# A change to a kernel

A Trainium2 kernel in Tile. Each change is traced through the code before it is run; then its result is given, and at the end why.

## The inputs

From the reference program:

~~~python
D_MODEL = 1024
BATCH = 1
SEQ = 512
DEPTH = 1
CHUNK = 64
LEFT_CHUNKS = 8
BAND = LEFT_CHUNKS + 1
N_HEADS = 16
HEAD_DIM = 64
D_ATTN = N_HEADS * HEAD_DIM
MAX_REL = 128
D_RNN = D_MODEL
N_RG_BLOCKS = 16
RG_BLOCK = D_RNN // N_RG_BLOCKS
CONV_W = 4
RG_C = 8.0
D_FF = ((8 * D_MODEL // 3 + 255) // 256) * 256
IN_COLS = 3 * D_ATTN + 2 * D_RNN + 2 * D_MODEL
EPS = 1e-6
NEG_INF = -1e30
kernel_name = "hybrid_chunked_attn_rglru_gated_block"
_drawn_inputs = setup_inputs
def setup_inputs(seed: int = 0) -> dict:
    key = jax.random.key(seed)
    ks = jax.random.split(key, 20)
    L = DEPTH
    def nrm(k, shape, fan_in):
        return jax.random.normal(k, shape, jnp.float32) * (fan_in ** -0.5)
    x = jax.random.normal(ks[0], (BATCH, SEQ, D_MODEL), jnp.float32)
    norm_mix_g = 1.0 + 0.05 * jax.random.normal(ks[1], (L, D_MODEL), jnp.float32)
    w_in = nrm(ks[2], (L, D_MODEL, IN_COLS), D_MODEL)
    b_merge = 0.01 * jax.random.normal(ks[3], (L, 2 * D_MODEL), jnp.float32)
    rel_table = 0.5 * jax.random.normal(ks[4], (L, N_HEADS, 2 * MAX_REL + 1), jnp.float32)
    w_attn_out = nrm(ks[5], (L, D_ATTN, D_MODEL), D_ATTN)
    conv_w = nrm(ks[6], (L, CONV_W, D_RNN), CONV_W)
    conv_b = 0.01 * jax.random.normal(ks[7], (L, D_RNN), jnp.float32)
    w_rg_r = nrm(ks[8], (L, N_RG_BLOCKS, RG_BLOCK, RG_BLOCK), RG_BLOCK)
    b_rg_r = 0.01 * jax.random.normal(ks[9], (L, D_RNN), jnp.float32)
    w_rg_i = nrm(ks[10], (L, N_RG_BLOCKS, RG_BLOCK, RG_BLOCK), RG_BLOCK)
    b_rg_i = 0.01 * jax.random.normal(ks[11], (L, D_RNN), jnp.float32)
    u = jax.random.uniform(ks[12], (L, D_RNN), jnp.float32, 0.9, 0.999)
    a0 = u ** (1.0 / RG_C)
    rg_lambda = jnp.log(a0) - jnp.log1p(-a0)
    w_rnn_out = nrm(ks[13], (L, D_RNN, D_MODEL), D_RNN)
    w_o = nrm(ks[14], (L, D_MODEL, D_MODEL), D_MODEL)
    norm_ffn_g = 1.0 + 0.05 * jax.random.normal(ks[15], (L, D_MODEL), jnp.float32)
    w_ffn_in = nrm(ks[16], (L, D_MODEL, 2 * D_FF), D_MODEL)
    w_ffn_out = nrm(ks[17], (L, D_FF, D_MODEL), D_FF)
    final_norm_g = 1.0 + 0.05 * jax.random.normal(ks[18], (D_MODEL,), jnp.float32)
    return {"x": x, "norm_mix_g": norm_mix_g, "w_in": w_in, "b_merge": b_merge,
            "rel_table": rel_table, "w_attn_out": w_attn_out, "conv_w": conv_w,
            "conv_b": conv_b, "w_rg_r": w_rg_r, "b_rg_r": b_rg_r, "w_rg_i": w_rg_i,
            "b_rg_i": b_rg_i, "rg_lambda": rg_lambda, "w_rnn_out": w_rnn_out, "w_o": w_o,
            "norm_ffn_g": norm_ffn_g, "w_ffn_in": w_ffn_in, "w_ffn_out": w_ffn_out,
            "final_norm_g": final_norm_g}
def setup_inputs(seed=0):
    import zlib
    import numpy as np
    out = dict(_drawn_inputs(seed))
    spreads = {}
    factors = {'norm_mix_g': 2.9,
     'b_merge': 25.827,
     'conv_b': 3.199,
     'b_rg_r': 38.212,
     'b_rg_i': 34.542,
     'norm_ffn_g': 4.39}
    for name, (base, spread) in spreads.items():
        noise = np.random.default_rng([zlib.crc32(name.encode()), seed]).standard_normal(out[name].shape)
        drawn = base * np.exp(spread * noise) if base else spread * noise
        out[name] = __import__('jax').numpy.asarray(drawn.astype(out[name].dtype))
    for name, factor in factors.items():
        out[name] = (out[name] * factor).astype(out[name].dtype)
    return out
~~~

## The kernel

This version passes the check below. Parts that the changes do not touch are left out, as marked.

~~~python
from contextlib import ExitStack
import concourse.bass as bass
import concourse.tile as tile
from concourse import mybir
from concourse._compat import with_exitstack
from concourse.masks import make_identity
F32 = mybir.dt.float32
F32R = mybir.dt.float32r
AF = mybir.ActivationFunctionType
ALU = mybir.AluOpType
PSUM = bass.MemoryType.PSUM
P = 128
D = 1024
S = 512
# ... lines 15 to 26 left out
V_CW, V_CB, V_BR, V_BI, V_LAM, V_BM, V_GF = 0, 32, 40, 48, 56, 64, 80
NV = 88
CW = 256
@with_exitstack
def block_kernel(ctx: ExitStack, tc: tile.TileContext, x, norm_mix_g, w_in, b_merge, rel_table,
# ... lines 32 to 34 left out
    pe, dve, act, pool, sp = nc.tensor, nc.vector, nc.scalar, nc.gpsimd, nc.sync
    def pool_of(name, bufs=1, side="left"):
        return tc.tile_pool(name=name, bufs=bufs, side=side, reuse_waits="tile")
    def opened(name, bufs=1, side="left"):
# ... lines 39 to 44 left out
    wp = ctx.enter_context(pool_of("wp", 2))
# ... lines 46 to 52 left out
    ps = ctx.enter_context(tc.tile_pool(name="ps", bufs=2, space=PSUM, reuse_waits="tile"))
    rg_stack = ExitStack()
    rgp = rg_stack.enter_context(tc.tile_pool(name="rg", bufs=1, space=PSUM, reuse_waits="tile"))
    dr = ctx.enter_context(tc.tile_pool(name="dr", bufs=1, space=bass.MemoryType.DRAM))
    def f(ap):
        return ap.bitcast(F32)
    def mm_tile(name, tag="mm"):
        return ps.tile([P, S], F32, tag=tag, bufs=4 if tag == "mm" else 2, name=name)
# ... lines 61 to 69 left out
    def cols(src, col, width=CW):
        return (src, col, width)
    chunks = []
    index = {}
    strassen = [f"f{w}{j}" for j in range(0, FT, 2) for w in "gu"]
    ahead_names = strassen[:4]
    def plan(name, *parts, rows=0, kts=KT):
        index[name] = len(chunks)
# ... lines 78 to 91 left out
        for at, n in ((6, 0), (7, 2), (7, 4), (7, 6)):
# ... lines 93 to 99 left out
    units = (2, 3), (4, 5), (6, 7), (8, 9), (1, 10)
    made = []
# ... lines 102 to 104 left out
    def load(name, k):
        _, parts, rows, kts = chunks[index[name]]
        wide = sum(width for *_, width in parts)
        n = min(4 * CW // wide, kts - k)
        at = rows + k * P
        pl, bufs = wp, 3
        if name in strassen and name[0] == "f":
            loads[0] += 1
            pl, bufs = (room[0], 1) if loads[0] % 4 == 0 else (wp, 3)
        raw = pl.tile([P, n, wide], F32, tag="raw", bufs=bufs, name=f"raw_{name}_{k}")
        to = 0
        for src, col, width in parts:
# ... lines 117 to 120 left out
    slots, loads = [0], [0]
# ... lines 122 to 125 left out
    def weight_sums(name):
# ... lines 127 to 132 left out
        a11, a21, a12, a22 = blocks_of()
        s21, s34 = (sums_room.tile([P, 2, 4, P], F32, tag=tag, bufs=1, name=f"{tag}_{name}")
                    for tag in ("s21", "s34"))
        s2, s1, s3, s4 = of_sums(s21, s34)
# ... lines 137 to 142 left out
        for group in ((("a11", a11), ("a12", a12)), (("s2", s2), ("s1", s1)), (("s3", s3), ("s4", s4)), (("a22", a22),)):
            pl, tag, bufs = sc, "a22", 2
            if len(group) == 2:
                slots[0] += 1
                pl, tag, bufs = (sums_room, "whl", 1) if slots[0] % 5 == 1 else (wp, "whl", 4)
# ... lines 148 to 156 left out
    def prefetch(n):
        while len(made) < min(n, len(chunks), index.get(barrier[0], len(chunks))):
# ... lines 159 to 165 left out
            for k in range(0, kts, step):
# ... lines 167 to 169 left out
                raw = raws.pop((name, k))
                if (name, k) in homes:
                    pl, tag, bufs, each = homes[name, k]
# ... lines 173 to 177 left out
                hl = wp.tile([P, 2, n_, wide], F32R, tag="whl", bufs=4, name=f"whl_{name}_{k}")
                if len(made) == 0 and k:
                    act.activation(hl[:, 0], raw[:], AF.Copy)
                    pool.tensor_sub(hl[:, 1], raw[:], f(hl[:, 0]))
                else:
                    split(hl[:, 0], hl[:, 1], raw[:])
                tiles.extend((hl, n) for n in range(n_))
            made.append(lambda part, k, at, tiles=tiles: tiles[k][0][:, part, tiles[k][1], at])
    def weights(name, ahead=1):
        prefetch(index[name] + 1 + ahead)
        return made[index[name]]
    def project(o, whl, c, xs, lo=0, hi=S):
        n = len(xs)
        for k in range(n):
            at = slice(c * P, (c + 1) * P)
            mm3(o[:, lo:hi], whl(0, k, at), whl(1, k, at),
                xs[k][:, 0, lo:hi], xs[k][:, 1, lo:hi], k == 0, k == n - 1)
    def right_side(blk_at, sums):
        out = {f"b{kh + 1}{half + 1}": lambda part, k, kh=kh, half=half: blk_at(kh, half, part, k)
               for kh in range(2) for half in range(2)}
        out.update({f"t{i + 1}": lambda part, k, i=i: sums[i][:, part, k] for i in range(4)})
        return out
    def product(o, w, b, start):
        for k in range(4):
            mm3(o, w[:, 0, k], w[:, 1, k], b(0, k), b(1, k), start and k == 0, k == 3, parts=True)
    def block_product(name, i, right, c):
        w = weights(name)
        p = ps.tile([P, 256], F32, tag="mm", bufs=4, name=f"p_{name}")
        q = (ss, ps)[i % 2].tile([P, 2, 256], F32, tag="st"[i % 2], bufs=2, name=f"q_{name}")
        a, b = (tg_.tile([P, 2, 256], F32, tag="tg", name=f"keep{n}_{name}") for n in "ab")
        def keep(o, src):
            act.activation(o, src, AF.Copy)
        product(p[:], w["a11"], right["b11"], True)
        keep(a[:, 0], p[:])
        product(q[:, 0], w["a12"], right["b21"], True)
        product(p[:], w["s2"], right["t2"], False)
        keep(a[:, 1], p[:])
        product(q[:, 1], w["s1"], right["t1"], True)
        keep(b[:, 0], q[:, 1])
        product(p[:], w["s3"], right["t3"], False)
        keep(b[:, 1], p[:])
        product(q[:, 1], w["s4"], right["b22"], False)
        dve.tensor_add(c[:, 3], b[:, 0], b[:, 1])
        dve.tensor_add(c[:, 0:2], q[:], a[:])
        product(p[:], w["a22"], right["t4"], False)
        keep(c[:, 2], p[:])
    xt = [nm.tile([P, D], F32, name=f"x{t}") for t in range(NT)]
    for t in range(2):
        sp.dma_start(out=xt[t][:], in_=x[t * P:(t + 1) * P, :])
    idle = tg_.tile([P, S], mybir.dt.bfloat16, tag="tg", name="idle")
    dve.memset(idle[:], 0.0)
    busy = ps.tile([P, S], F32, tag="mm", bufs=4, name="busy")
    for _ in range(16):
# ... lines 231 to 241 left out
    for t in range(2, NT):
        sp.dma_start(out=xt[t][:], in_=x[t * P:(t + 1) * P, :])
    load("gr0", 0)
    wrg_raw = nm.tile([P, 8, P], F32, name="wrg_raw")
    for n, w in enumerate((w_rg_r, w_rg_i)):
        pairs = w.rearrange("(t two) d e -> two d t e", two=2)
        for e in range(2):
            at = slice(HD * (n ^ e), HD * (n ^ e) + HD)
            sp.dma_start(out=wrg_raw[e * HD:e * HD + HD, :, at], in_=pairs[e])
    vr = nm.tile([NV, P], F32, name="vr")
    sp.dma_start(out=vr[V_CW:V_CW + 32, :], in_=conv_w.rearrange("w (t p) -> (w t) p", p=P))
    for at, vec, n in ((V_CB, conv_b, 8), (V_BR, b_rg_r, 8), (V_BI, b_rg_i, 8), (V_LAM, rg_lambda, 8), (V_BM, b_merge, 16),
                       (V_GF, norm_ffn_g, 8)):
        sp.dma_start(out=vr[at:at + n, :], in_=vec.rearrange("(t p) -> t p", p=P))
# ... lines 256 to 263 left out
    def scaled(pl, src, ssq, name, t):
        rs = rstd(ssq[t], f"{name}{t}")
        xsc = pl.tile([P, D], F32, tag="xs", bufs=2, name=f"xs_{name}{t}")
        dve.tensor_scalar(xsc[:], src[t][:], rs[:, 0:1], None, ALU.mult)
        return xsc, rs
    def turned(xs, jp, g, dst, half, name, whole_of=None):
        pt = ps.tile([P, 2, 256], F32, tag="t", bufs=2, name=f"pt_{name}{half}_{jp}")
        for i in range(2):
            for j in range(2):
                pe.transpose(pt[:, j, i * P:(i + 1) * P], xs[i][:, (jp + j) * P:(jp + j + 1) * P], ident[:])
        for j in range(2):
            jj = jp + j
            hi, lo = dst(jj, 0, half), dst(jj, 1, half)
            if hi is not None:
                act.activation(hi, pt[:, j], AF.Identity, scale=g[:, jj:jj + 1])
                dve.scalar_tensor_tensor(lo, pt[:, j], g[:, jj:jj + 1], f(hi), ALU.mult, ALU.subtract)
            if whole_of and j == 0:
                act.activation(whole_of(jj, half), pt[:, j], AF.Identity, scale=g[:, jj:jj + 1])
            elif whole_of:
                dve.tensor_scalar(whole_of(jj, half), pt[:, j], g[:, jj:jj + 1], None, ALU.mult)
    def norm_half(pl, src, ssq, g, dst, half, name):
        xs = [scaled(pl, src, ssq, name, 2 * half + i)[0] for i in range(2)]
        for jp in range(0, KT, 2):
            turned(xs, jp, g, dst, half, name)
    def features(pl, tag, name):
        t = pl.tile([P, KT, 2, S], F32R, tag=tag, name=name)
# ... lines 290 to 296 left out
    gm_p = ps.tile([P, S], F32, tag="t", bufs=2, name="gm_p")
# ... lines 298 to 307 left out
    def first_half(name):
        whl = weights(name, 0)
        for c in range(2):
            first[name, c] = mm_tile(f"po_{name}_{c}")
            project(first[name, c], whl, c, xnT, 0, 256)
# ... lines 313 to 317 left out
    vp = ps.tile([P, S], F32, tag="t", bufs=2, name="vp")
# ... lines 319 to 324 left out
    for to, of in ((slice(0, HD), slice(HD, P)), (slice(HD, P), slice(0, HD))):
        dve.tensor_copy(hb[to, 32:40], hb[of, 8:16])
    gf = vc[:, V_GF:V_GF + 8]
# ... lines 328 to 332 left out
    def bias_tile(h):
        b = aw.tile([P, S], F32, tag="bias", bufs=2, name=f"bias{h}")
        src = ext_d[h:h + 1, 0:S]
        band = bass.AP(tensor=src.tensor, offset=src.offset, ap=[[1, P], [1, S]])
# ... lines 337 to 340 left out
    def softplus_neg():
# ... lines 342 to 352 left out
        s2 = cp.tile([P, 8], F32, name="sp_s2")
        pool.tensor_mul(s2[:], s[:], s[:])
        poly = cp.tile([P, 8], F32, name="sp_p")
        pool.tensor_scalar(poly[:], s2[:], 1.0 / 17, 1.0 / 15, ALU.mult, ALU.add)
        for c in (13, 11, 9, 7, 5, 3):
            pool.tensor_mul(poly[:], poly[:], s2[:])
            pool.tensor_scalar(poly[:], poly[:], 1.0 / c, None, ALU.add)
        pool.tensor_mul(poly[:], poly[:], s2[:])
# ... lines 361 to 398 left out
    def rnn_gates(j, xc, xch, g):
        pos = rgp.tile([P, 2, S], F32, tag="rg", bufs=1, name=f"rg{j}")
        with tc.manual_schedule(engines={mybir.EngineType.PE}):
            for i, (w, x_) in enumerate(((0, 1), (0, 0), (1, 0))):
# ... lines 403 to 405 left out
        tr, ti = (rw.tile([P, S], F32, tag=f"gt{n}", bufs=(2, 3)[n], name=f"gt{j}_{n}") for n in range(2))
# ... lines 407 to 421 left out
    def big(n, shape, dtype, name):
        return rnp.tile(shape, dtype, tag=f"big{n}", bufs=1, name=name)
    def rnn_scan(j, u, a, ti, g):
# ... lines 425 to 427 left out
        if j % 2 == 0:
            rnn_pairs.append(big(j // 2, [P, 2, 2, S], F32R, f"rnn{j}"))
# ... lines 430 to 433 left out
    rnn = []
    rnn_pairs = []
    held = []
# ... lines 437 to 442 left out
    def tile_of(name, c, tag="mm", ahead=1):
        whl = weights(name, ahead)
        if (name, c) in first:
            po = first[name, c]
            project(po, whl, c, xnT, 256, S)
        else:
            po = mm_tile(f"po_{name}_{c}", tag)
            project(po, whl, c, xnT)
# ... lines 451 to 456 left out
    def drams(name):
        return [dr.tile([P, 2, S], F32, name=f"{name}_{n}") for n in range(4)]
    sums_d = [drams(f"sums{u}") for u in range(len(units))]
# ... lines 460 to 464 left out
    def fo_block(i, cc):
        return square(w_ffn_out, i, cc)
# ... lines 467 to 469 left out
    def spill(w, unit, to, r, pinned=False):
        for n in range(4):
            in_order(sp.dma_start(out=r[n], in_=square(w, unit[n // 2], n % 2)), pinned)
        b11, b12, b21, b22 = r
        for out_, i, a_, b_ in ((b11, 0, b12, b11), (b12, 2, b22, b12), (b22, 1, b22, b11), (b21, 3, b21, b22)):
            yield
            late = pinned and w is w_ffn_out
            in_order((pool if late else dve).tensor_sub(out_, a_, b_), late)
            if out_ is not b11:
                sp.dma_start(out=to[i][:], in_=out_)
            if out_ is b22:
                sp.dma_start(out=to[0][:], in_=b11)
# ... lines 482 to 484 left out
    def spill_of(w, u, pl, tag, bufs):
        name, unit, to = {id(w_v): ("v", units_v, sums_v), id(w_o): ("o", units_o, sums_o)}.get(id(w), ("f", units, sums_d))
        r = [pl.tile([P, 2, S], F32, tag=tag, bufs=bufs, name=f"spill{name}{u}_{n}")[:] for n in range(4)]
        return spill(w, unit[u], to[u], r, w is w_o)
    first_sums = {name: [dr.tile([P, 2, 4, P], F32, name=f"sums_{name}_{n}") for n in range(2)] for name in ahead_names}
    def spill_in(name, at):
        col = chunks[index[name]][1][0][1]
        both = big(at, [P, 2, 4, CW], F32, f"spill_{name}")
        r = [both[:, n] for n in range(2)]
        for n in range(2):
            in_order(sp.dma_start(out=r[n], in_=w_ffn_in[n * S:(n + 1) * S, col:col + CW].rearrange("(k p) e -> p k e", p=P)), True)
        s2, s3, s4, s1 = (r[n][:, :, i * P:(i + 1) * P] for n in range(2) for i in range(2))
        yield
        in_order(pool.tensor_add(s1, s3, s1), True)
        pool.tensor_sub(s3, s2, s3)
        yield
        in_order(pool.tensor_sub(s2, s1, s2), True)
        pool.tensor_sub(s4, s4, s2)
        for to, of in zip(first_sums[name], ((s2, s1), (s3, s4))):
            for i in range(2):
                sp.dma_start(out=to[:, i], in_=of[i])
    def at_once(steps):
        for _ in steps:
# ... lines 508 to 510 left out
    for j in range(0, KT, 2):
        if j >= 4:
            at_once(spill_of(w_v, j // 2 - 2, early, "spill", 4))
        for c in range(2):
            conv[j + c] = rnn_conv(j + c, tile_of(f"xr{j}", c, ahead=2))
        for c in range(2):
            po = tile_of(f"gr{j}", c, "mm" if j == 0 else "t")
# ... lines 518 to 522 left out
    ss = ctx.enter_context(tc.tile_pool(name="ss", bufs=2, space=PSUM, reuse_waits="tile"))
# ... lines 524 to 530 left out
    def q_tile(pr):
# ... lines 532 to 534 left out
        for e in range(2):
            own, other = halves(e)
            src = backwards(po[own, :])
            act.activation(blocks(q[own, e]), src, AF.Copy, scale=0.125)
            dve.scalar_tensor_tensor(blocks(q[other, e]), src, 0.125, blocks(f(q[own, e])), ALU.mult, ALU.subtract)
        qk[pr] = [q]
    def k_tile(pr):
        po = mm_tile(f"po_k{pr}")
        project(po, weights(f"qk{pr}"), 1, xnT)
        kh = qk_pool(pr).tile([P, 2, S], F32R, tag="qk", bufs=3, name=f"kh{pr}")
        kl = qk_pool(pr).tile([P, 2, S], F32R, tag="qk", bufs=3, name=f"kl{pr}")
        for e in range(2):
            own, other = halves(e)
            act.activation(kh[own, e], po[own, :], AF.Copy)
            dve.tensor_sub(kl[own, e], po[own, :], f(kh[own, e]))
            pool.tensor_copy(kh[other, e], kh[own, e])
            pool.tensor_copy(kl[other, e], kl[own, e])
        qk[pr] += [kh, kl]
# ... lines 553 to 558 left out
    aw_stack, aw = opened("aw", 2, "right")
# ... lines 560 to 562 left out
    def scores(h):
        pr, e = divmod(h, 2)
        q, kh, kl = qk[pr]
# ... lines 566 to 574 left out
        prob = [aw2.tile([P, (qb + 1) * P], F32, tag=f"p{qb}", name=f"p{h}_{qb}") for qb in range(NT)]
        banks = [ss.tile([P, S], F32, tag="s", bufs=2, name=f"s{h}_{i}") for i in range(2)] + [mm_tile(f"s{h}_2")]
        scs = [banks[0][:, 0:P], banks[0][:, P:3 * P], banks[1][:, 0:3 * P], banks[2][:]]
        for qb in range(NT):
            w = (qb + 1) * P
            qs = q[:, e, qb * P:(qb + 1) * P]
            pe.matmul(scs[qb], qs, kh[:, e, 0:w], start=True, stop=False)
# ... lines 582 to 596 left out
    def transposed(h, prob):
        pp = [aw2.tile([P, 2, S], F32R, tag="pt", bufs=4, name=f"pp{h}_{i}") for i in range(3)]
        pt = [mm_tile(f"pT{h}_{i}", ("t", "t", "mm")[i]) for i in range(3)]
# ... lines 600 to 603 left out
        for i, n in enumerate((512, 384, 384)):
# ... lines 605 to 626 left out
    def output():
# ... lines 628 to 630 left out
        if pr % 2 == 0:
            aT_pairs.append(big(pr // 2, [P, 2, 2, S], F32R, f"aT{pr}"))
# ... lines 633 to 649 left out
    sources = {"b11": (0, 0), "b21": (1, 0), "b22": (1, 1), "t1": 0, "t2": 1, "t3": 2, "t4": 3}
    wv, xv32, xv = {}, {}, {}
    def wv_part(name, u):
        n = sources[name]
        raw = wp.tile([P, 2, S], F32, tag="raw", bufs=3, name=f"raw_v{name}_{u}")
        sp.dma_start(out=raw[:], in_=sums_v[u][n][:] if name[0] == "t" else square(w_v, units_v[u][n[0]], n[1]))
        hl = wp.tile([P, 2, 2, S], F32R, tag="whl", bufs=4, name=f"whl_v{name}_{u}")
        split_pair(hl, raw[:])
# ... lines 658 to 661 left out
    def xn_block(which, part):
        i, j = int(which[0]) - 1, int(which[1]) - 1
        return f(xnT_all[:, 4 * j:4 * j + 4, part, (lo_half, hi_half)[i]])
    def xv_sum(name):
# ... lines 666 to 668 left out
        if name in ("s1", "s3"):
            (first_, a_), (then, b_) = (("add", "21"), ("add", "22")) if name == "s1" else (("add", "11"), ("sub", "21"))
# ... lines 671 to 673 left out
        elif name == "s2":
            dve.tensor_sub(o, xv32["s1"][:], xn_block("11", 0))
            dve.tensor_sub(o, o, xn_block("11", 1))
        else:
            dve.tensor_sub(o, xn_block("12", 0), xv32["s2"][:])
            dve.tensor_add(o, o, xn_block("12", 1))
    def xv_split(n, name):
        o = xv[name] = big(n, [P, 2, 4, 256], F32R, f"xv_{name}")
# ... lines 682 to 697 left out
    def v_of(gr, t):
        v = aw.tile([P, 4, 4, HD], F32R, tag="v", bufs=8, name=f"v{gr}_{t}")
# ... lines 700 to 702 left out
    def v_keep(gr, t, bank):
        at = gr, t // 2
        if at not in kept:
            kept[at] = aw.tile([P, 2, S], F32, tag="qk", bufs=3, name=f"kept{gr}_{t}")
        act.activation(kept[at][:, t % 2], bank[:], AF.Copy)
    def v_split(gr, t, src):
        v = v_of(gr, t)
        split(v[:, :, 0::3], v[:, :, 1:3], by_heads(src))
# ... lines 711 to 714 left out
    for j in range(KT):
        if j in (1, 3):
            at_once(spill_of(w_o, j // 2, aw, "v", 8))
        if j in (4, 5, 6, 7):
            xv_sum(("s1", "s2", "s4", "s3")[j - 4])
        if j == 6:
            blocks_v("b11")
        if j == 7:
            blocks_v("b21")
# ... lines 724 to 726 left out
    with tc.manual_schedule(engines={mybir.EngineType.PE}):
        chain, second = ([mm_tile(f"pv_{tag}{i}", tag) for i in range(2)] for tag in ("mm", "t"))
        fifth = [ss.tile([P, S], F32, tag="s", bufs=2, name=f"pv_s{i}") for i in range(2)]
        for n, name in enumerate(("s1", "s2", "s4", "s3")):
            if n < 2:
                xv_split(n, name)
        v_multiply("a11", "b11", chain, True)
        for i in range(2):
            v_keep(0, i, chain[i])
        blocks_v("t1")
        v_multiply("a12", "b21", second, True)
        for i in range(2):
            v_finish(0, i, second[i])
        blocks_v("t2")
        xv_split(2, "s4")
        v_multiply("s1", "t1", fifth, True)
        for i in range(2):
            v_keep(1, 2 + i, fifth[i])
        blocks_v("b22")
        xv_split(3, "s3")
        v_multiply("s2", "t2", chain, False)
        for i in range(2):
            v_keep(1, i, chain[i])
        blocks_v("t3")
        v_multiply("s4", "b22", fifth, False)
        for i in range(2):
            v_finish(1, i, fifth[i])
        blocks_v("t4")
        v_multiply("s3", "t3", chain, False, (0,))
        v_finish(1, 2, chain[0])
        prob = scores(0)
        v_multiply("s3", "t3", chain, False, (1,))
        v_finish(1, 3, chain[1])
        weights("qk1", 0)
# ... lines 761 to 775 stand in the diff
                project_all(before)
                weigh(h, pp)
                project_all(after)
    output()
    aw2_stack.close()
    wo_stack, wop = opened("wo", 4)
    mT_all, mT = features(xnp, "xn", "mT")
    wo = {}
    def wo_part(name, src):
        raw = wp.tile([P, 2, S], F32, tag="raw", bufs=3, name=f"raw_{name}")
        sp.dma_start(out=raw[:], in_=src)
        u = int(name[-1])
        if name[:-2] in ("b22", "t1"):
            pl, tag, bufs = (aw, "v", 8) if name[0] == "b" else ((qkp, aw)[u], "qk", 3)
            hi, lo = (pl.tile([P, 2, S], F32R, tag=tag, bufs=bufs, name=f"whl_{name}_{part}") for part in ("hi", "lo"))
            split(hi[:], lo[:], raw[:])
            wo[name] = (hi, lo)
            return
        pl = wp if name[:-2] == "t2" else wop
        hl = pl.tile([P, 2, 2, S], F32R, tag="whl", bufs=4, name=f"whl_{name}")
        split_pair(hl, raw[:])
        wo[name] = (hl[:, 0], hl[:, 1])
    def blocks_wo(name):
        n = sources[name]
        for u in range(2):
            wo_part(f"{name}_{u}", sums_o[u][n][:] if name[0] == "t" else square(w_o, units_o[u][n[0]], n[1]))
    def m_at(tile_, at):
        return mT_all[:, 2 * tile_:2 * tile_ + 2, :, at]
    def m32(which, u):
        half, tile_ = int(which[0]) - 1, int(which[1]) - 1
        return za_tiles[2 * u + tile_][:, :, (lo_half, hi_half)[half]]
    def m_sum(name, u):
        op, out, a, b = {"s1": (dve.tensor_add, "22", "21", "22"), "s2": (dve.tensor_sub, "22", "22", "11"),
                         "s4": (dve.tensor_sub, "12", "12", "22"), "s3": (dve.tensor_sub, "21", "11", "21")}[name]
        op(m32(out, u), m32(a, u), m32(b, u))
    homes_m = {"a11": (0, lo_half), "a12": (1, lo_half), "a22": (1, hi_half), "s1": (0, hi_half), "s2": (0, lo_half),
               "s4": (1, lo_half), "s3": (0, hi_half)}
    m_parts = {(name, u): m_at(2 * u + i, at) for name, (i, at) in homes_m.items() for u in range(2)}
    def m_split(name, u):
        o = m_parts[name, u]
        split(o[:, :, 0], o[:, :, 1], m32({"s1": "22", "s2": "22", "s4": "12", "s3": "21"}[name], u))
    for j in range(KT):
        if j in (1, 2, 3, 5):
            blocks_wo(("b11", "b21", "b22", 0, "t1")[j - 1])
        py = mm_tile(f"po_ya{j}")
# ... lines 821 to 823 left out
        at = lo_half if j % 4 < 2 else slice(0, S)
# ... lines 825 to 827 left out
        if j % 4 == 3:
            m_sum("s1", j // 4)
            m_split("s1", j // 4)
            for name in ("s2", "s4", "s3"):
# ... lines 832 to 835 left out
    blocks_wo("t2")
    h_tags = {(2, 0): (ss, "s", 2), (3, 0): (ss, "s", 2), (0, 0): (ps, "t", 2), (1, 0): (ps, "t", 2),
              (0, 1): (ps, "mm", 4), (1, 1): (ps, "mm", 4)}
    bank = {}
    def bank_of(t, cc):
        if (t, cc) not in bank:
            pl, tag, bufs = h_tags[t, cc]
            bank[t, cc] = pl.tile([P, S], F32, tag=tag, bufs=bufs, name=f"po_h{t}_{cc}")
        return bank[t, cc]
    def h_multiply(a, b, half, cc, start, tokens=range(2), us=range(2)):
        for u in us:
            x, w = m_parts[a, u], wo[f"{b}_{u}"]
# ... lines 848 to 852 left out
    def h_read(half, cc, into, tokens=range(2)):
        for i in tokens:
            hs = ht[2 * into[0] + i][:, into[1] * S:(into[1] + 1) * S]
            dve.scalar_tensor_tensor(hs, bank_of(2 * half + i, cc)[:], 0.5, hs, ALU.mult, ALU.add)
    hsq, q2s = [], {}
    def square_h(t, cc):
        if t not in q2s:
            q2s[t] = cp.tile([P, 2], F32, tag="hsq2", bufs=2, name=f"hsq2_{t}")
        junk = tg_.tile([P, S], F32, tag="tg", name=f"hj{t}_{cc}")
        act.activation(junk[:], ht[t][:, cc * S:(cc + 1) * S], AF.Square, accum_out=q2s[t][:, cc:cc + 1])
    def summed_h(t):
        q = cp.tile([P, 1], F32, tag="ssq", bufs=4, name=f"hsq{t}")
        dve.tensor_reduce(q[:], q2s[t][:], mybir.AxisListType.X, ALU.add)
        sd = cp.tile([P, 1], F32, tag="sd", bufs=4, name=f"sd_ffn{t}")
        act.activation(sd[:], q[:], AF.Sqrt, bias=eps_t[:], scale=1.0 / D)
        return sd
    def scaled_h(t, sd):
        rs = cp.tile([P, 1], F32, tag="rs", bufs=4, name=f"rs_ffn{t}")
        dve.reciprocal(rs[:], sd[:])
        o = x32p.tile([P, D], F32, tag="xs", bufs=2, name=f"xs_ffn{t}")
        dve.tensor_scalar(o[:], ht[t][:], rs[:, 0:1], None, ALU.mult)
        return o
    def finish_h(t, cc):
# ... lines 876 to 902 stand in the diff
    h_multiply("a11", "b11", 1, 0, True)
    for u in range(2):
        m_split("s2", u)
    h_read(1, 0, (0, 0))
    blocks_wo("t3")
    h_multiply("a12", "b21", 0, 0, True)
    for t in range(2):
        finish_h(t, 0)
    for u in range(2):
        m_split("s4", u)
    blocks_wo("t4")
    h_multiply("s1", "t1", 0, 1, True)
# ... lines 915 to 926 stand in the diff
    qk_stack.close()
    rnn_stack.close()
    hn_stack, hnp = opened("hnT", 1, "right")
    sums_stack, sums_room = opened("sums", 1, "right")
    x32_stack, x32p = opened("x32", 1, "right")
    bl = {at: hnp.tile([P, 2, 4, 256], F32R, name=f"hn{at[0]}{at[1]}") for at in ((0, 0), (1, 0), (1, 1))}
    x32 = [x32p.tile([P, 2, S], F32, name=f"x32_{i}") for i in range(4)]
    def f_at(k, half):
        return x32[k // 2][:, k % 2, half * 256:half * 256 + 256]
    def hn_at(k, part, half):
        return bl[k // 4, half][:, part, k % 4] if (k // 4, half) in bl else None
    finish_h(0, 1)
    sd = [summed_h(0)]
    finish_h(1, 1)
    xs = [scaled_h(0, sd[0])]
    xs.append(scaled_h(1, summed_h(1)))
    h_multiply("s3", "t3", 1, 0, False, us=(0,))
    h_multiply("s3", "t3", 1, 0, False, (0,), us=(1,))
    h_read(1, 0, (1, 1), (0,))
    for jp in (0, 2):
        turned(xs, jp, gf, hn_at, 0, "ffn", f_at)
    h_multiply("s3", "t3", 1, 0, False, (1,), us=(1,))
# ... lines 949 to 956 stand in the diff
    h_multiply("a22", "t4", 1, 0, False, (1,), us=(0,))
    turned(xs, 6, gf, hn_at, 0, "ffn", f_at)
    xs = [scaled_h(2, summed_h(2))]
    h_multiply("a22", "t4", 1, 0, False, (1,), us=(1,))
    finish_h(3, 0)
    xs.append(scaled_h(3, summed_h(3)))
    wo_stack.close()
    xn_stack.close()
    acp = ctx.enter_context(pool_of("act", 13))
    bt_stack, btp = opened("bt")
    act2 = []
    def act_tile(j):
        o = acp.tile([P, 2, S], F32, tag="act", name=f"act{j}")
        act2.append(o)
        return o
    def swiglu_gate(pg, j):
        tg = tg_.tile([P, S], F32, tag="tg", name=f"tf{j}")
        act.activation(tg[:], pg[:], AF.Silu)
        return tg
    def sums(name):
        t = acp.tile([P, 4, 256], F32, tag="act", name=f"sum_{name}")
        return t
    def of_x(kh, half, i):
        return x32[2 * kh + i][:, :, half * 256:half * 256 + 256]
    def halves_of(dst, op, in0, in1):
        for i in range(2):
# ... lines 983 to 1001 stand in the diff
    def right_sum(t):
# ... lines 1003 to 1094 stand in the diff
        o = act2[i]
        hi, lo = (acp.tile([P, 2, S], F32R, tag="act", bufs=13, name=f"act_{part}{i}") for part in ("hi", "lo"))
        act.activation(hi[:], o[:], AF.Copy)
        pool.tensor_sub(lo[:], o[:], f(hi[:]))
        actT[i] = (hi, lo)
    rooms = [(wp, "whl", 4)]
    raw_rooms = [(wp, 3)]
    parts_made = [0]
    def fo_part(name, src):
        raw_pl, bufs = raw_rooms[parts_made[0] % len(raw_rooms)]
        raw = raw_pl.tile([P, 2, S], F32, tag="raw", bufs=bufs, name=f"raw_{name}")
        sp.dma_start(out=raw[:], in_=src)
        pl, tag, bufs = rooms[parts_made[0] % len(rooms)]
        parts_made[0] += 1
        hl = pl.tile([P, 2, 2, S], F32R, tag=tag, bufs=bufs, name=f"whl_{name}")
        split_pair(hl, raw[:])
        return hl
    plain = {}
# ... lines 1113 to 1119 stand in the diff
            pl, bufs = (sc, 1) if n == 3 else (wp, 3)
            return pl.tile([P, 2, S], F32, tag="raw", bufs=bufs, name=f"spill_last_{n}")
        def fetch(n, i, cc):
            t = blank(n)
            sp.dma_start(out=t[:], in_=fo_block(units[-1][i], cc))
            return t
        def keep(n, t):
            sp.dma_start(out=sums_d[-1][n][:], in_=t[:])
        b11, b12, b22, b21 = fetch(0, 0, 0), fetch(1, 0, 1), fetch(2, 1, 1), fetch(3, 1, 0)
        dve.tensor_sub(b11[:], b12[:], b11[:])
        keep(0, b11)
        dve.tensor_sub(b12[:], b22[:], b12[:])
        keep(2, b12)
        dve.tensor_sub(b22[:], b22[:], b11[:])
        keep(1, b22)
        dve.tensor_sub(b21[:], b21[:], b22[:])
        keep(3, b21)
    steps = late()
    for j in range(4, FT, 2):
        if j == FT - 2:
            split_act(0)
            for cc in range(2):
                fo_plain(0, cc)
        next(steps, None)
        g, u = (sc.tile([P, 4, 256], F32, tag=f"c{w}", name=f"c_{w}{j}") for w in "gu")
        block_product(f"fg{j}", 0, hn_right, g)
        o = act_tile(j)[:].rearrange("p a b -> p (a b)")
# ... lines 1147 to 1153 stand in the diff
    bt_stack.close()
    sums_stack.close()
    hn_stack.close()
    op = ctx.enter_context(pool_of("out", 4, "right"))
    rooms[:] = [(wp, "whl", 4)] * 4 + [(op, "whl", 6)] * 6
    raw_rooms[:] = [(op, 4)] * 2 + [(wp, 3)] * 3 + [(op, 4)] * 2
    parts_made[0] = 2
    g_fin = op.tile([P, D], F32, bufs=1, name="g_fin")
    act.dma_start(out=g_fin[:], in_=final_norm_g.partition_broadcast(P))
    osq = [cp.tile([P, 4], F32, name=f"osq{t}") for t in range(NT)]
    def out_norm(t, parts):
        part = cp.tile([P, 1], F32, tag="part", bufs=2, name=f"part{t}")
        if parts > 1:
            dve.tensor_reduce(part[:], osq[t][:, 0:parts], mybir.AxisListType.X, ALU.add)
            dve.tensor_scalar(part[:], part[:], 1.0 / D, EPS, ALU.mult, ALU.add)
        else:
            dve.tensor_scalar(part[:], osq[t][:, 0:1], 1.0 / D, EPS, ALU.mult, ALU.add)
        return part
    def h_norm(t, part, i):
# ... lines 1173 to 1178 left out
        sp.dma_start(out=out[t * P:(t + 1) * P, 384:], in_=ht[t][:, 384:])
        act.dma_start(out=out[t * P:(t + 1) * P, 0:384], in_=ht[t][:, 0:384])
    c_tags = {(t, cc): ((ps, "mm", 4) if cc == 0 else (ss, "s", 2) if t < 2 else (ps, "t", 2)) for t in range(NT) for cc in range(2)}
    quarter = {(t, cc): pl.tile([P, S], F32, tag=tag, bufs=bufs, name=f"po_out{t}_{cc}") for (t, cc), (pl, tag, bufs) in c_tags.items()}
    def plain_tile(i, t, cc, start, at=every, o=None):
# ... lines 1184 to 1193 left out
    def part_of(name, u):
        half, tile_ = divmod({"a11": 0, "a12": 1, "a21": 2, "a22": 3}[name], 2)
        return act2[units[u][tile_]][:, :, half * 256:half * 256 + 256]
    def act_part(name, u):
        src = sum_of[name, u] if name[0] == "s" else part_of(name, u)
        o = op.tile([P, 2, 2, 256], F32R, tag="act", bufs=8, name=f"x_{name}{u}")
        split_pair(o, src)
        acts[name, u] = o
    def act_sum(name, u):
        if name == "s1":
            if u % 2 == 0:
                s_tiles.append(acp.tile([P, 2, 2, 256], F32, tag="act", bufs=13, name=f"s_{u}"))
            o = s_tiles[-1][:, u % 2]
            dve.tensor_add(o, part_of("a21", u), part_of("a22", u))
        elif name == "s2":
            o = s_tiles[u // 2][:, u % 2]
            dve.tensor_sub(o, o, part_of("a11", u))
        elif name == "s3":
            o = part_of("a21", u)
            dve.tensor_sub(o, part_of("a11", u), o)
        else:
            o = part_of("a12", u)
# ... lines 1216 to 1219 left out
    of_weights = {"b11": (0, 0), "b21": (1, 0), "b22": (1, 1)}
    parts_w = {}
    def made_sums(a):
        for u in range(len(units)):
            if (a, u) not in sum_of:
                sum_of[a, u] = act_sum(a, u)
    def make(a, b, us=None):
        if a[0] == "s":
            made_sums(a)
        for u in us or range(len(units)):
            src = fo_block(units[u][of_weights[b][0]], of_weights[b][1]) if b[0] == "b" else sums_d[u]["t1 t2 t3 t4".split().index(b)][:]
            if a == "a12":
                act_part(a, u)
            parts_w[b, u] = fo_part(f"{b}_{u}", src)
            if a != "a12":
                act_part(a, u)
    def multiply(a, b, half, cc, start, tokens=range(2), us=None, at=every):
        for u in us or range(len(units)):
            for i in tokens:
                x, w = acts[a, u], parts_w[b, u]
                tok = slice(i * P, (i + 1) * P)
                for k in range(2):
                    mm3(quarter[2 * half + i, cc][:, at], x[:, 0, k, tok], x[:, 1, k, tok], w[:, 0, k, at], w[:, 1, k, at],
                        start and u == 0 and k == 0, u == len(units) - 1 and k == 1, parts=True)
    def read(half, cc, into, tokens=range(2)):
        for i in tokens:
            hs = ht[2 * into[0] + i][:, into[1] * S:(into[1] + 1) * S]
            dve.tensor_add(hs, quarter[2 * half + i, cc][:], hs)
    def finish(cc, t, po, eng, i, at, added=False):
# ... lines 1249 to 1253 left out
    def squared(cc, t, i, at):
        junk = op.tile([P, S], F32, tag="junk", bufs=2, name=f"oj{t}_{i}")
# ... lines 1256 to 1259 left out
    for u in range(2):
        sum_of["s1", u] = act_sum("s1", u)
    with tc.manual_schedule(engines={mybir.EngineType.PE, mybir.EngineType.DVE, mybir.EngineType.Activation}):
        make("a12", "b21")
# ... lines 1264 to 1267 left out
        make("a11", "b11")
        for t, cc in ((0, 1), (1, 1)):
            add(t, cc)
        make("s1", "t1")
        for t, cc in ((2, 1), (3, 1)):
            add(t, cc)
        multiply("a12", "b21", 0, 0, False)
        multiply("a11", "b11", 1, 0, True)
        make("s2", "t2", (0, 1, 2))
        read(1, 0, (0, 0))
        make("s2", "t2", (3, 4))
        multiply("s1", "t1", 0, 1, True)
        make("s4", "b22", (0, 1, 2))
        read(0, 1, (1, 1))
        make("s4", "b22", (3, 4))
        multiply("s2", "t2", 1, 0, False)
        make("s3", "t3", (0, 1, 2))
        read(1, 0, (0, 1))
        make("s3", "t3", (3, 4))
        multiply("s4", "b22", 0, 1, False)
        make("a22", "t4")
        for t in range(2):
            finish(0, t, quarter[t, 0], pool, 0, every)
        multiply("s3", "t3", 1, 0, False, (0,))
        multiply("s3", "t3", 1, 0, False, (1,))
# ... lines 1293 to 1300 left out
        multiply("a22", "t4", 1, 0, False, (0,))
        finish(1, 3, None, pool, 0, every, True)
        most, last = range(len(units) - 1), [len(units) - 1]
        multiply("a22", "t4", 1, 0, False, (1,), most)
        multiply("a22", "t4", 1, 0, False, (1,), last, slice(0, CW))
        rest = ps.tile([P, CW], F32, tag="mm", bufs=4, name="po_rest")
        x, w = acts["a22", last[0]], parts_w["t4", last[0]]
# ... lines 1308 to 1321 left out
_INS = ["x", "norm_mix_g", "w_in", "b_merge", "rel_table", "w_attn_out", "conv_w", "conv_b", "w_rg_r", "b_rg_r",
        "w_rg_i", "b_rg_i", "rg_lambda", "w_rnn_out", "w_o", "norm_ffn_g", "w_ffn_in", "w_ffn_out", "final_norm_g"]
def kernel(**inputs):
    import numpy as _np
    import concourse.bacc as _bacc
    from concourse.bass_utils import run_bass_kernel_spmd as _run
# ... lines 1328 to 1340 left out
~~~

## The check

Each version is built for the chip and then run in the instruction-level simulator with its race detector on. The run must end, and the outputs must be finite and agree with the reference within bounds. A version can fail by a data race, a semaphore race, a deadlock, NaN or inf, wrong values, a read of memory that it has not written, or a refusal by the build. The simulator fills memory that was never written with NaN and refuses most reads of bytes that still belong to an earlier tile. Tile gives a tile its slot at its first write; tiles of one tag take their slots in the order in which the code first writes them, while other ready work may be reordered; a deadlock over slots is found when the kernel is built.

## Change 1, to the kernel above

~~~diff
--- before.py
+++ after.py
@@ -761,15 +761,19 @@
         for i in range(2):
             v_multiply("a22", "t4", chain, False, (i,))
             v_split(0, 2 + i, chain[i][:])
-    spilling = {name: spill_in(name, 2 + n % 2) for n, name in enumerate(ahead_names)}
-    steps_at = {1: (0,), 2: (1,), 3: (0,), 4: (0,), 5: (2, 1), 6: (1,), 7: (3, 2), 8: (2,), 9: (3,), 10: (3,)}
+    def spills():
+        r = [big(n, [P, 2, 2, S], F32, f"spill_a{n}") for n in (2, 3)]
+        yield from spill(w_ffn_out, units[0], sums_d[0], [r[n // 2][:, n % 2] for n in range(4)], True)
+    spilling = [spills()] + [spill_in(name, 2 + n % 2) for n, name in enumerate(ahead_names)]
+    steps_at = {1: (0,), 3: (0,), 4: (0,), 5: (0,), 6: (0, 1), 7: (2, 1), 8: (1,), 9: (2,), 10: (2,),
+                9: (2, 3), 10: (2,), 11: (3,), 12: (3, 4), 13: (), 14: (4,), 15: (4,)}
     with tc.manual_schedule(engines={mybir.EngineType.PE}):
         for h in range(HEADS):
             pp = transposed(h, prob)
             if h + 1 < HEADS:
                 prob = scores(h + 1)
             for n in steps_at.get(h, ()):
-                next(spilling[ahead_names[n]], None)
+                next(spilling[n], None)
             before, after = laid[h].split("|")
             with tc.issue_after(anchors[0].ins), tc.issue_after(anchors[1].ins):
                 output()
@@ -876,27 +880,26 @@
         h_read(t // 2, cc, (t // 2, cc), (t % 2,))
         square_h(t, cc)
     first_w = {}
-    def first_tile(pl, tag, bufs, keys, *srcs):
+    def first_tile(pl, tag, bufs, low, keys, srcs):
         name = "_".join(keys[0])
         raw = wp.tile([P, 2, 4, P], F32, tag="raw", bufs=3, name=f"raw_{name}")
         for i, src in enumerate(srcs):
-            sp.dma_start(out=raw[:, i] if len(srcs) > 1 else raw[:], in_=src)
+            sp.dma_start(out=raw[:, i], in_=src)
         o = pl.tile([P, 2, 2, 4, P], F32R, tag=tag, bufs=bufs, name=f"whl_{name}")
         act.activation(o[:, :, 0], raw[:], AF.Copy)
-        pool.tensor_sub(o[:, :, 1], raw[:], f(o[:, :, 0]))
+        low.tensor_sub(o[:, :, 1], raw[:], f(o[:, :, 0]))
         for i, key in enumerate(keys):
             first_w[key] = o[:, i]
     def first_block(name, half, kh):
         col = chunks[index[name]][1][0][1] + half * P
         return w_ffn_in[kh * S:(kh + 1) * S, col:col + P].rearrange("(k p) e -> p k e", p=P)
     def first_a1(name):
-        first_tile(wp, "whl", 4, ((name, "a11"), (name, "a12")), first_block(name, 0, 0), first_block(name, 0, 1))
-    def first_a22(names):
-        first_tile(wp, "whl", 4, [(name, "a22") for name in names], *(first_block(name, 1, 1) for name in names))
-    def first_s(name, which, pl=None, tag="whl", bufs=4):
-        keys = (("s2", "s1"), ("s3", "s4"))[which]
-        first_tile(pl or wp, tag, bufs, [(name, key) for key in keys], first_sums[name][which][:])
-    n0, n1, n2, n3 = ahead_names
+        first_tile(wp, "whl", 4, pool, ((name, "a11"), (name, "a12")), [first_block(name, 0, kh) for kh in range(2)])
+    def first_pair(key, of, pl=None, bufs=4):
+        at = ("s2", "s1", "s3", "s4", "a22").index(key)
+        names = ahead_names[2 * of:2 * of + 2]
+        first_tile(pl or wp, "whl", bufs, dve, [(name, key) for name in names],
+                   [first_block(name, 1, 1) if key == "a22" else first_sums[name][at // 2][:, at % 2] for name in names])
     written = ExitStack()
     written.enter_context(tc.manual_schedule(
         engines={mybir.EngineType.PE}))
@@ -915,12 +918,12 @@
     h_read(0, 1, (1, 1))
     for u in range(2):
         m_split("s3", u)
-    first_a1(n0)
-    first_a1(n1)
+    first_a1(ahead_names[0])
+    first_a1(ahead_names[1])
     h_multiply("s2", "t2", 1, 0, False)
     h_read(1, 0, (0, 1))
-    first_a1(n2)
-    first_a1(n3)
+    first_a1(ahead_names[2])
+    first_a1(ahead_names[3])
     for t in range(2):
         h_multiply("s4", "b22", 0, 1, False, (t,))
     aw_stack.close()
@@ -949,8 +952,8 @@
     square_h(2, 1)
     h_read(1, 0, (1, 1), (1,))
     square_h(3, 1)
-    first_s(n0, 1, sums_room, "whl", 1)
-    first_s(n1, 1, x32p, "whl", 1)
+    first_pair("s4", 0, sums_room, 1)
+    first_pair("s4", 1, x32p, 1)
     h_multiply("a22", "t4", 1, 0, False, (0,))
     turned(xs, 4, gf, hn_at, 0, "ffn", f_at)
     finish_h(2, 0)
@@ -983,19 +986,23 @@
             op(dst[:, 2 * i:2 * i + 2], in0(i), in1(i))
     def own_half(t):
         return lambda i: t[:, 2 * i:2 * i + 2]
-    firsts = {}
-    first_q = [ss.tile([P, 2, 256], F32, tag="s", bufs=2, name=f"q_{name}") for name in (n0, n1)]
-    for n, name in enumerate(ahead_names):
-        p_ = ps.tile([P, 256], F32, tag="mm", bufs=4, name=f"p_{name}")
-        firsts[name] = p_[:], first_q[n % 2], acp.tile([P, 4, 256], F32, tag="act", name=f"c_{name}")
+    firsts = {name: (ps.tile([P, 256], F32, tag="mm", bufs=4, name=f"p_{name}"),
+                     acp.tile([P, 4, 256], F32, tag="act", name=f"c_{name}")) for name in ahead_names}
     def right_of(b):
         if b[0] == "t":
             o = bt[int(b[1]) - 1]
             return lambda part, k: o[:, part, k]
         o = bl[int(b[1]) - 1, int(b[2]) - 1]
         return lambda part, k: o[:, part, k]
-    def first_product(name, to, a, b, start):
-        product(to, first_w[name, a], right_of(b), start)
+    def first_product(n, to, a, b, start):
+        product(to, first_w[ahead_names[n], a], right_of(b), start)
+    def of_pair(key):
+        both = []
+        def at(n):
+            if n % 2 == 0:
+                both[:] = [ss.tile([P, 2, 256], F32, tag="s", bufs=2, name=f"q_{key}_{ahead_names[n]}")]
+            return both[0][:, n % 2]
+        return at
     def copied(o, src):
         act.activation(o, src, AF.Copy)
     bt = []
@@ -1003,92 +1010,73 @@
         o = btp.tile([P, 2, 4, 256], F32R, name=f"bt{len(bt)}")
         split(o[:, 0], o[:, 1], t[:])
         bt.append(o)
-    for n, name in enumerate(ahead_names):
-        p_, q_, c_ = firsts[name]
-        first_product(name, p_, "a11", "b11", True)
-        copied(c_[:, 0], p_)
-        first_product(name, q_[:, n // 2], "a12", "b21", True)
-        dve.tensor_add(c_[:, 0], q_[:, n // 2], c_[:, 0])
+    second = of_pair("a12")
+    for n, (p_, c_) in enumerate(firsts.values()):
+        first_product(n, p_[:], "a11", "b11", True)
+        copied(c_[:, 0], p_[:])
+        if n == 2:
+            for jp in (4, 6):
+                turned(xs, jp, gf, hn_at, 1, "ffn", f_at)
+        q_ = second(n)
+        first_product(n, q_, "a12", "b21", True)
+        dve.tensor_add(c_[:, 0], q_, c_[:, 0])
         if n == 1:
             act.activation(warm[:], xs[1][:, 0:1], AF.Silu)
-        for jp in ((), (0, 2), (4, 6), ())[n]:
-            turned(xs, jp, gf, hn_at, 1, "ffn", f_at)
-        if n == 1:
+            for jp in (0, 2):
+                turned(xs, jp, gf, hn_at, 1, "ffn", f_at)
             t1 = sums("t1")
             halves_of(t1, dve.tensor_sub, lambda i: of_x(0, 1, i), lambda i: of_x(0, 0, i))
             right_sum(t1)
-        if n < 2:
-            first_s(name, 0)
+            first_pair("s1", 0)
         elif n == 2:
-            first_a22((n0, n1))
+            first_pair("s1", 1)
     t2, t3, t4 = (sums(f"t{i}") for i in range(2, 5))
     halves_of(t2, dve.tensor_sub, lambda i: of_x(1, 1, i), own_half(t1))
     right_sum(t2)
+    first_pair("s2", 0)
     halves_of(t3, dve.tensor_sub, lambda i: of_x(1, 1, i), lambda i: of_x(0, 1, i))
     right_sum(t3)
+    first_pair("s2", 1)
     halves_of(t4, dve.tensor_sub, lambda i: of_x(1, 0, i), own_half(t2))
     right_sum(t4)
     hn_right = right_side(lambda kh, half, part, k: bl[kh, half][:, part, k], bt)
-    def gated(a, b, j):
+    def gated(a, j):
         o = act_tile(j)[:].rearrange("p a b -> p (a b)")
-        act.activation(o, firsts[a][2][:].rearrange("p a b -> p (a b)"), AF.Silu)
-        dve.tensor_mul(o, o, firsts[b][2][:].rearrange("p a b -> p (a b)"))
-    for name in (n0, n1):
-        p_, q_, c_ = firsts[name]
-        first_product(name, q_[:, 0], "s4", "b22", True)
-        copied(c_[:, 1], q_[:, 0])
-    for name in (n0, n1):
-        p_, q_, c_ = firsts[name]
-        first_product(name, q_[:, 1], "s1", "t1", True)
-        copied(c_[:, 3], q_[:, 1])
-        dve.tensor_add(c_[:, 1], q_[:, 1], c_[:, 1])
-    first_s(n2, 0)
-    for name in (n0, n1):
-        p_, q_, c_ = firsts[name]
-        first_product(name, p_, "s2", "t2", False)
-        dve.tensor_add(c_[:, 1], p_, c_[:, 1])
-    first_s(n3, 0)
-    for name in (n0, n1):
-        p_, q_, c_ = firsts[name]
-        first_product(name, p_, "s3", "t3", False)
-        dve.tensor_add(c_[:, 3], p_, c_[:, 3])
-    first_s(n2, 1, sums_room, "whl", 1)
-    first_s(n3, 1)
+        g, u = (firsts[name][1][:].rearrange("p a b -> p (a b)") for name in ahead_names[a:a + 2])
+        act.activation(o, g, AF.Silu)
+        dve.tensor_mul(o, o, u)
+    for key, right in (("s4", "b22"), ("s1", "t1")):
+        into = of_pair(key)
+        for n, (p_, c_) in enumerate(firsts.values()):
+            q_ = into(n)
+            first_product(n, q_, key, right, True)
+            if key == "s4":
+                copied(c_[:, 1], q_)
+            else:
+                copied(c_[:, 3], q_)
+                dve.tensor_add(c_[:, 1], q_, c_[:, 1])
     x32_stack.close()
     sc_stack, sc = opened("sc", 2)
     room[0] = sc
-    for name in (n0, n1):
-        p_, q_, c_ = firsts[name]
-        first_product(name, p_, "a22", "t4", False)
-        copied(c_[:, 2], p_)
-    gated(n0, n1, 0)
-    first_a22((n2, n3))
-    for name in (n2, n3):
-        q_ = ss.tile([P, 2, 256], F32, tag="s", bufs=2, name=f"q_{name}")
-        firsts[name] = firsts[name][0], q_, firsts[name][2]
-        first_product(name, q_[:, 1], "s1", "t1", True)
-        copied(firsts[name][2][:, 3], q_[:, 1])
-    for name in (n2, n3):
-        p_, q_, c_ = firsts[name]
-        first_product(name, p_, "s2", "t2", False)
-        copied(c_[:, 1], p_)
-    assert len(made) == index[n0]
+    for n, (p_, c_) in enumerate(firsts.values()):
+        if n % 2 == 0:
+            first_pair("s3", n // 2)
+        first_product(n, p_[:], "s2", "t2", False)
+        dve.tensor_add(c_[:, 1], p_[:], c_[:, 1])
+    for n, (p_, c_) in enumerate(firsts.values()):
+        if n % 2 == 0:
+            first_pair("a22", n // 2)
+        first_product(n, p_[:], "s3", "t3", False)
+        dve.tensor_add(c_[:, 3], p_[:], c_[:, 3])
+    assert len(made) == index[ahead_names[0]]
     made.extend([None] * 4)
     barrier[0] = None
     weights("fg4", 0)
-    for name in (n2, n3):
-        p_, q_, c_ = firsts[name]
-        first_product(name, q_[:, 1], "s4", "b22", False)
-        dve.tensor_add(c_[:, 1], q_[:, 1], c_[:, 1])
-    for name in (n2, n3):
-        p_, q_, c_ = firsts[name]
-        first_product(name, p_, "s3", "t3", False)
-        dve.tensor_add(c_[:, 3], p_, c_[:, 3])
-    for name in (n2, n3):
-        p_, q_, c_ = firsts[name]
-        first_product(name, p_, "a22", "t4", False)
-        copied(c_[:, 2], p_)
-    gated(n2, n3, 2)
+    for n, (p_, c_) in enumerate(firsts.values()):
+        first_product(n, p_[:], "a22", "t4", False)
+        copied(c_[:, 2], p_[:])
+        if n % 2:
+            gated(n - 1, n - 1)
     written.close()
     actT = {}
     def split_act(i):
@@ -1113,7 +1101,7 @@
     def fo_plain(i, cc):
         plain[i, cc] = fo_part(f"fo{i}_{cc}", fo_block(i, cc))
     def late():
-        for u in range(4):
+        for u in (1, 2, 3):
             yield from spill_of(w_ffn_out, u, acp, "act", 13)
     def spill_last():
         def blank(n):
@@ -1147,7 +1135,6 @@
         act.activation(o, g[:].rearrange("p a b -> p (a b)"), AF.Silu)
         next(steps, None)
         block_product(f"fu{j}", 1, hn_right, u)
-        next(steps, None)
         dve.tensor_mul(o, o, u[:].rearrange("p a b -> p (a b)"))
     spill_last()
     sc_stack.close()
~~~

### Trace

1. Hunks, in order.
- Attention loop: a fifth generator, `spills()`, takes `big(2)` and `big(3)`. `steps_at` is rewritten with keys 9 and 10 given twice, and it now indexes `spilling` directly.
- `first_tile` takes `low` and a list `srcs`. `first_a22` and `first_s` become `first_pair`.
- The four `first_a1` calls use the long names.
- `first_pair("s4", ...)` goes to `sums_room` and `x32p`, tag "whl", one buffer each.
- `firsts` becomes four (p, c) pairs, and `of_pair` makes q tiles in `ss`, tag "s".
- The product order is rewritten over all four names.
- `late()` covers units 1 to 3. One `next(steps)` per trip is removed.

2. `steps_at`: a Python literal keeps the last value of a repeated key. The effective table is 1:(0), 3:(0), 4:(0), 5:(0), 6:(0,1), 7:(2,1), 8:(1), 9:(2,3), 10:(2), 11:(3), 12:(3,4), 13:(), 14:(4), 15:(4).
- Generator 0 has four yields in `spill`, so it needs five calls: 1, 3, 4, 5, 6.
- Each `spill_in` needs three. Generator 1 has 6, 7, 8. Generator 2 has 7, 9, 10. Generator 3 has 9, 11, 12. Generator 4 has 12, 14, 15.
All finish, so every DRAM sum is written in full. The duplicated keys lose no step.

3. Data of unit 0: `spill(w_ffn_out, units[0], sums_d[0], ...)` writes `to[1]`, `to[2]`, `to[3]` by `sp.dma_start(out=to[i][:], in_=out_)` and `to[0]` at b22. `late` in `spill` is true, so Pool subtracts SBUF from SBUF, which is legal. `late()` may therefore skip u=0. Four yields for each of three units need 13 calls. FT is 22, so j = 4..20 gives nine trips and 18 calls. That closes.

4. Slots among the spills: tag big2 holds `spill_a2`, then generator 1 (index 0, at h=6 after generator 0 ends), then generator 3 (index 2, at h=9 after generator 1 ended at 8). Tag big3 holds `spill_a3`, then generator 2 from 7 to 10, then generator 4 from 12 to 15. Between spills every user ends before the next one starts.

5. Who else uses these tags? `output()` has `if pr % 2 == 0: aT_pairs.append(big(pr // 2, ...))`. Pair 4, heads 8 and 9, takes big2. Pair 6, heads 12 and 13, takes big3. `output()` runs once per head plus once after the loop, so it lags by at most one head if it handles one head's or pair's result per call. The deciding lines of its body are left out. On that reading, aT4 is first written at h=9 or 10 and aT6 at h=13 or 14.
- Before the change, big2 carried generators 0 (1, 3, 4) and 2 (5, 7, 8), finished at h=8. big3 was finished at h=10. Both ended before the aT tile appeared.
- After it, big2 is first written by generator 3 at h=9, ahead of that trip's `output()`, and its last accesses are traced at h=12. aT4 arrives between them. big3 is held from 12 to 15 while aT6 arrives near 13 or 14.

6. Is that crossing only a delay, or a cycle? aT4 cannot get its slot until the Pool subtractions and stores traced at h=11 and h=12 finish. The aT4 write empties `oacc`, the SBUF tile of tag `tg` that `weigh` fills from its PSUM bank. PE is under `manual_schedule`, so its later work stays in written order, and the "mm" and "t" banks number four and two. If the aT4 write does not run, a later `weigh` finds no `oacc` slot and cannot empty its bank, so PE stalls some heads later. The Pool instructions that write s1 at 11 and s2 at 12 pass through `in_order(..., True)`. If that pins them behind attention work of their own head that waits for the aT4 write, the circle closes. If it pins only to each other or to early anchors, they may run early and free big2. The body of `in_order` is left out. The finding is a likely deadlock, not one closed on every reading.

7. `first_tile`: raw is [P,2,4,P] and each source is [P,4,P]. `first_sums[name][at // 2][:, at % 2]` maps s2→(0,0), s1→(0,1), s3→(1,0), s4→(1,1), matching `((s2, s1), (s3, s4))` in `spill_in`. a22 has `at` 4 but takes the other branch. DVE subtracts SBUF operands of equal shape starting at partition 0, so no quadrant mismatch arises. Keys (name, key) exist for both names of a pair before use.

8. Slots of wp "whl", four: the four a1 tiles fill them. s1 of pair 0 is requested at n=1, after name 0's a12 product, and s1 of pair 1 at n=2, after name 1's. s2 of pair 0 waits for name 2 and s2 of pair 1 for name 3, whose products are written already. s3 follows s1's last product. a22 of pair 0 is requested in the s3 loop, after all s2 products. `weights("fg4", 0)` comes after all s3 products, which frees two wp slots, and `sums_room` is free after s4. No cycle appears here.

9. PSUM: four p tiles hold the four "mm" banks throughout. Do both halves of one q bank with `start=True` spoil each other? The half of n=0 is a finished group when n=1 begins, and the PSUM page of the Trainium skill says first_mm clears bits, not data. Each p keeps its own bank, starts only at a11, and continues with s2, s3, a22 under start False. q uses "s" in pairs of two: a12, s4, s1, each read before its slot is reused.

10. Values: c0 = a11·b11 + a12·b21. c1 = s4·b22 + s1·t1 + p after s2. c3 = s1·t1 + p after s3. c2 = p after a22. These equal the old sums. `gated(0, 0)` at n=1 and `gated(2, 2)` at n=3 pair g with u and append act2 in order.

11. Reads of x32: `turned` for jp 0 and 2, half 1, stands before t1, which reads x32 0 and 1. jp 4 and 6 run at n=2, before t2. `bl[1,1]` is complete before the s4 product. `x32_stack.close()` follows the last x32 and s4 use. Products a11 and a12 need only half 0, written before.

12. Weighing: the rewritten product order closes everywhere. The open place is the lengthened hold of big2 and big3 across aT4 and aT6, with Pool and DMA work traced after the aT tile's first write and PE fixed in order. A slot cycle found at build is the leading forecast. Passing remains possible if the pinned work depends on nothing late.

Verdict before the run: it deadlocks (chance of passing: 42 in 100).

### Result

The version passed the check.

## Why change 1 passed

A near version deadlocked:

~~~text
DeadlockException: Deadlock detected!
Tile h0_4565 (needed by I-4569, InstDMACopy from kernel.py::839) is waiting for a slot of tag 'z' of pool 'z' (bufs=4); all of that tag's slots are held by zb0_438, zb2_439, zb4_440, zb6_441.
Tile spill_a2_3745 (needed by I-3747, InstDMACopy from kernel.py::472) is waiting for a slot of tag 'big2' of pool 'rnn' (bufs=1); all of that tag's slots are held by aT4_3606.
Tile po_ya4_4420 (needed by I-4431, InstMatmult from kernel.py::62) is waiting for a slot of tag 'mm' of pool 'ps' (bufs=4); all of that tag's slots are held by po_ya0_4246, po_ya1_4295, po_ya2_4334, po_ya3_4385.
[cut]
~~~

From that version to this one:

~~~diff
--- before.py
+++ after.py
@@ -765,7 +765,7 @@
         r = [big(n, [P, 2, 2, S], F32, f"spill_a{n}") for n in (2, 3)]
         yield from spill(w_ffn_out, units[0], sums_d[0], [r[n // 2][:, n % 2] for n in range(4)], True)
-    spilling = [spill_in(name, 2 + n % 2) for n, name in enumerate(ahead_names)] + [spills()]
-    steps_at = {1: (0,), 2: (1,), 3: (0,), 4: (0,), 5: (2, 1), 6: (1,), 7: (3, 2), 8: (2,), 9: (3,), 10: (3,),
-                11: (4,), 12: (4,), 13: (4,), 14: (4,), 15: (4, 4)}
+    spilling = [spills()] + [spill_in(name, 2 + n % 2) for n, name in enumerate(ahead_names)]
+    steps_at = {1: (0,), 3: (0,), 4: (0,), 5: (0,), 6: (0, 1), 7: (2, 1), 8: (1,), 9: (2,), 10: (2,),
+                9: (2, 3), 10: (2,), 11: (3,), 12: (3, 4), 13: (), 14: (4,), 15: (4,)}
     with tc.manual_schedule(engines={mybir.EngineType.PE}):
         for h in range(HEADS):
@@ -1136,5 +1136,4 @@
         next(steps, None)
         block_product(f"fu{j}", 1, hn_right, u)
-        next(steps, None)
         dve.tensor_mul(o, o, u[:].rearrange("p a b -> p (a b)"))
     spill_last()
~~~

The tightest place is tag `big2`, with one buffer, shared by the spills and `aT4`. The deciding rule is stated with the check: tiles of one tag take slots in written order of first write.

Here `spills()` is generator 0 and starts at `1: (0,)`, long before `aT4`. The last `big2` spill is generator 3. It starts in `9: (2, 3)`, and `next(spilling[n], None)` stands before that trip's `output()`. The last `big3` spill, generator 4, starts at 12, ahead of `aT6`, the tile of heads 12 to 15. Each first `next` writes its tile, and later calls only use it. `aT4` and `aT6` then wait for spills made of loads, Pool subtractions and stores. The body of `in_order` is left out, but the pass shows that its pins close no circle here, so the wait ends.

The near version put `spills()` last, with `11: (4,)`. Its message shows `spill_a2_3745` waiting for `big2` held by `aT4_3606`, and the tile numbers also put `aT4` first. `aT4` is likely held until the `po_ya` products read it. Those wait for `mm` slots, and an `h0` load waits for `z` slots. The stalled spill load likely blocks the pinned or queued work behind it. The cut message does not print the closing edge.

The removed `next(steps, None)` is safe: nine trips with two calls give 18, and three units need 13.

On a chip. No chip run of this version is shown, and a pass in the simulator leaves that open.

The trace in hindsight. Step 6 went wrong. Step 5 found that generator 3 first writes `big2` at h=9 "ahead of that trip's `output()`", and step 6 then treated that order as the hazard. It let the forecast rest on the chance that a spill held while `aT4` waits depends, through `in_order`, on PE progress of its own head. The spill bodies show DRAM loads, Pool subtractions of those loads and stores, with no attention operand, so data does not tie the work to that head. Only the pins of `in_order` could, and the pass shows that they close no circle. The dangerous direction is the reverse: a spill whose first write follows a long-lived aT tile. Step 5 held the facts needed: heads 8 and 9 belong to pair 4, and `next` precedes `output()`. Checking every generator's first call against its aT tile would have shown, on step 5's reading of `output()`, all four `ahead_names` spills and `spills()` on the safe side.

Steps 2, 3 and 4 recount correctly, including the repeated keys. Steps 7 to 11 hold on the printed lines. The trace named no second fault.

To carry over. When staged work borrows a one-buffer tag that a long-lived tile takes later, compare the trip of each borrower's first write with the long-lived tile's first write. Where the borrower comes first, check only that it can finish without the later tile.
